# A change to a kernel

A Trainium2 kernel in Tile. Each change is traced through the code before it is run; then its result is given, and at the end why.

## The inputs

From the reference program:

~~~python
D_MODEL = 1024
BATCH = 1
SEQ = 1024
DEPTH = 1
N_M = 4
HD_M = 128
MW = N_M * HD_M
MLSTM_CHUNK = 128
CONV_W = 5
N_A = 4
HD_A = 64
AW = N_A * 2 * HD_A
D_MIX = MW + AW
Q_BLOCK = 128
REL_BUCKETS = 32
REL_MAX_DIST = 128
D_FF = 4 * D_MODEL
EPS = 1e-6
C_QK_M = 0
C_V_M = 2 * MW
C_O_M = 3 * MW
C_G = 4 * MW
C_Q_A = C_G + 4 * N_M
C_K_A = C_Q_A + AW
C_V_A = C_K_A + AW
D_IN = C_V_A + AW
kernel_name = 'hybrid_mlstm_diffattn_block'
_drawn_inputs = setup_inputs
def setup_inputs(seed: int = 0) -> dict:
    key = jax.random.key(seed)
    ks = jax.random.split(key, 20)
    f32 = jnp.float32
    nrm = lambda k, s, sc: jax.random.normal(k, s, f32) * sc
    forget_base = jnp.array([0.0, 1.0, 0.0, 1.0], f32)[:, None] * jnp.linspace(3.0, 6.0, N_M, dtype=f32)[None, :]
    return {
        'x': nrm(ks[0], (BATCH, SEQ, D_MODEL), 1.0),
        'norm1_g': 1.0 + nrm(ks[1], (DEPTH, D_MODEL), 0.02),
        'w_in': nrm(ks[2], (DEPTH, D_MODEL, D_IN), D_MODEL ** -0.5),
        'conv_w': nrm(ks[3], (DEPTH, CONV_W, 2 * MW), CONV_W ** -0.5),
        'conv_b': nrm(ks[4], (DEPTH, 2 * MW), 0.01),
        'gate_b': forget_base[None] + nrm(ks[5], (DEPTH, 4, N_M), 0.1),
        'mlstm_norm_g': 1.0 + nrm(ks[6], (DEPTH, MW), 0.02),
        'q_norm_g': 1.0 + nrm(ks[7], (DEPTH, HD_A), 0.02),
        'k_norm_g': 1.0 + nrm(ks[8], (DEPTH, HD_A), 0.02),
        'lambdas': nrm(ks[9], (DEPTH, 4, HD_A), 0.1),
        'diff_norm_g': 1.0 + nrm(ks[10], (DEPTH, AW), 0.02),
        'rel_bias': nrm(ks[11], (REL_BUCKETS, N_A), 0.5),
        'w_out': nrm(ks[12], (DEPTH, D_MIX, D_MODEL), D_MIX ** -0.5),
        'norm2_g': 1.0 + nrm(ks[13], (DEPTH, D_MODEL), 0.02),
        'w_ff1': nrm(ks[14], (DEPTH, D_MODEL, D_FF), D_MODEL ** -0.5),
        'w_ff2': nrm(ks[15], (DEPTH, D_FF, D_MODEL), D_FF ** -0.5),
    }
def setup_inputs(seed=0):
    import zlib
    import numpy as np
    out = dict(_drawn_inputs(seed))
    spreads = {}
    factors = {'conv_b': 8.0,
     'mlstm_norm_g': 7.942,
     'q_norm_g': 5.437,
     'k_norm_g': 5.831,
     'lambdas': 5.165,
     'diff_norm_g': 5.466,
     'norm2_g': 3.322}
    for name, (base, spread) in spreads.items():
        noise = np.random.default_rng([zlib.crc32(name.encode()), seed]).standard_normal(out[name].shape)
        drawn = base * np.exp(spread * noise) if base else spread * noise
        out[name] = __import__('jax').numpy.asarray(drawn.astype(out[name].dtype))
    for name, factor in factors.items():
        out[name] = (out[name] * factor).astype(out[name].dtype)
    return out
~~~

## The kernel

This version passes the check below. Parts that the changes do not touch are left out, as marked.

~~~python
import heapq
import math
from contextlib import ExitStack, nullcontext
import concourse.bass as bass
import concourse.tile as tile
from concourse import mybir
from concourse._compat import with_exitstack
from concourse.masks import make_identity
F32 = mybir.dt.float32
F32R = mybir.dt.float32r
AF = mybir.ActivationFunctionType
ALU = mybir.AluOpType
PSUM = bass.MemoryType.PSUM
P = 128
S = 1024
D = 1024
KT = D // P
NC = S // P
NH = 4
HB = 512
# ... lines 21 to 26 left out
NTOE = 1408
V_G1 = 0
V_CW = 8
V_CB = 48
V_MG = 56
V_DG = 60
V_G2 = 64
V_QG = 72
V_KG = 73
V_GI = 74
V_GF = 75
# ... lines 38 to 43 stand in the diff
    const = ctx.enter_context(tc.tile_pool(reuse_waits="tile", name="const", bufs=1))
    m_dram = tc.dram_tile([64, P], F32, name="m_dram")
    sc_dram = tc.dram_tile([64, P], F32, name="sc_dram")
    dec_dram = tc.dram_tile([64, 1], F32, name="dec_dram")
    bt_dram = tc.dram_tile([NH, 2048], F32, name="bt_dram")
    r_dram = tc.dram_tile([NC, P], F32, name="r_dram")
    vm_dram = tc.dram_tile([NC, P, 512], F32, name="vm_dram")
    va_dram = tc.dram_tile([NC, P, 512], F32, name="va_dram")
    k_dram = [[tc.dram_tile([P, 2, HB], F32, name=f"k_dram{h}{g}") for g in range(2)] for h in range(NH)]
    q_dram = [[tc.dram_tile([P, 2, HB], F32, name=f"q_dram{h}{g}") for g in range(2)] for h in range(NH)]
    mf_dram = [[tc.dram_tile([P, HB], F32, name=f"mf_dram{h}{g}") for g in range(2)] for h in range(NH)]
    y_dram = [[tc.dram_tile([P, HB], F32, name=f"y_dram{l}{n}") for n in range(KT)] for l in range(2)]
    x_dram = [tc.dram_tile([P, HB], F32, name=f"x_dram{c}") for c in range(N_FIRST)]
    g_dram = [[tc.dram_tile([2, P, HB], F32, name=f"g_dram{i}_{j}") for j in range(N_PAIR // 2)] for i in range(7)]
# ... lines 58 to 62 left out
    vecs = const.tile([P, V_LM], F32, name="vecs")
    def vcol(i, n=1):
        return vecs[:, i : i + n]
# ... lines 66 to 73 left out
    def parameters():
        nc.vector.tensor_scalar(mg, vcol(V_MG, 4), 0.5 * math.sqrt(P), None, op0=ALU.mult)
        nc.vector.tensor_scalar(dg, vcol(V_DG, 4), math.sqrt(P) * (1.0 - LAM_INIT), None, op0=ALU.mult)
        nc.vector.tensor_scalar(g2, vcol(V_G2, 8), math.sqrt(D), None, op0=ALU.mult)
        nc.vector.tensor_scalar(nqk, vcol(V_QG), vcol(V_KG), -8.0, op0=ALU.mult, op1=ALU.mult)
        for i in range(2):
            l = lam[:, 128 * i : 128 * i + 64]
            nc.vector.tensor_tensor_reduce(
                l, l, lam[:, 128 * i + 64 : 128 * i + 128], 1.0, 0.0, ALU.mult, ALU.add, lms[:, i : i + 1]
# ... lines 83 to 91 left out
    apool = actx.enter_context(tc.tile_pool(reuse_waits="tile", name="apool", bufs=1))
    hhi = [apool.tile([P, S], F32R, name=f"hhi{k}") for k in range(KT)]
    hlo = [apool.tile([P, S], F32R, name=f"hlo{k}") for k in range(KT)]
    rb = apool.tile([P, S], F32, name="rb")
    rcol = apool.tile([P, NC], F32, name="rcol")
    latest = [None]
    copied, earlier = [None], []
    def act(*args, **kw):
        copied[0] = nc.scalar.activation(*args, **kw).ins
    def issued():
        i = earlier[-4] if len(earlier) >= 4 else None
        return tc.issue_after(i) if i is not None else nullcontext()
    loaded = [None]
    def mm3(out, ahi, alo, bhi, blo, start, stop):
        nc.tensor.matmul(out, ahi, bhi, start=start, stop=False)
        nc.tensor.matmul(out, ahi, blo, start=False, stop=False)
        latest[0] = nc.tensor.matmul(out, alo, bhi, start=False, stop=stop).ins
    w2ctx, wctx = ExitStack(), ExitStack()
    wraw = w2ctx.enter_context(tc.tile_pool(reuse_waits="tile", name="wraw", bufs=1))
    for i in range(2):
        wraw.tile([P, 1056], F32, tag="raw", name=f"raw_first{i}", bufs=2)
    wraw.tile([P, 56], F32, name="between")
    wpools, wsize = [], (2176, 2176, 2176, 2048, 2176)
    for name, slots, ctx2 in (("wpool2", (0, 1), w2ctx), ("wpool3", (2, 3, 4), wctx)):
        wpools.append(ctx2.enter_context(tc.tile_pool(reuse_waits="tile", name=name, bufs=1)))
        for i in slots:
            wpools[-1].tile([P, wsize[i]], F32R, tag=f"w{i}", name=f"w_first{i}")
    wturn = [0]
    def w_both(i, name, n=1024):
        w = wpools[0 if i < 2 else 1].tile([P, wsize[i]], F32R, tag=f"w{i}", name=f"w_{name}")
        return w[:, 0:n], w[:, n : 2 * n]
    def w_tiles(name, n=1024):
        i = wturn[0] % (5 if len(wpools) == 2 else 2)
        wturn[0] += 1
        raw = wraw.tile([P, 1056], F32, tag="raw", name=f"raw_{name}", bufs=2)
        return *w_both(i, name, n), raw
    def wstage(name, lo_eng, n=1024):
        hi, lo, raw = w_tiles(name, n)
        def load(src, at, n):
            sl = slice(at, at + n)
            nc.sync.dma_start(raw[:, sl], src[:, sl])
            with issued():
                nc.scalar.activation(hi[:, sl], raw[:, sl], AF.Copy)
            lo_eng.tensor_tensor(lo[:, sl], raw[:, sl], hi[:, sl].bitcast(F32), op=ALU.subtract)
        return hi, lo, load
    def wsplit(src, name, lo_eng=None, n=1024):
        hi, lo, load = wstage(name, lo_eng or nc.gpsimd, n)
        load(src, 0, n)
        return hi[:, 0:n], lo[:, 0:n]
    gctx = ExitStack()
    gp = gctx.enter_context(tc.tile_pool(reuse_waits="tile", name="gates", bufs=1, side="right"))
    kgctx = ExitStack()
    kgp = kgctx.enter_context(tc.tile_pool(reuse_waits="tile", name="kgp", bufs=1, side="right"))
    sctx = ExitStack()
    stp = sctx.enter_context(tc.tile_pool(reuse_waits="tile", name="start", bufs=1, side="right"))
    order = ExitStack()
    order.enter_context(tc.manual_schedule())
    zs = [kgp.tile([P, 4, HB], F32, tag="z0", name="z0"), None]
    with tc.tile_pool(reuse_waits="tile", name="ps0", bufs=1, space=PSUM) as ps0:
        lam = stp.tile([P, 256], F32, name="lam")
        total = stp.tile([P, NC], F32, name="total")
        rpad = stp.tile([P, 32], F32, name="rpad")
# ... lines 154 to 178 stand in the diff
        hs = [hs[:, j] for j in range(4)]
        kt = [wraw.tile([P, 1056], F32, tag="raw", name=f"raw_k{i}", bufs=2) for i in range(2)]
        kr = [kt[j // 2][:, (j % 2) * HB : (j % 2 + 1) * HB] for j in range(4)]
        k1 = wpools[1].tile([P, wsize[4]], F32, tag="w4", name="raw_k1")
# ... lines 183 to 210 stand in the diff
        A12 = [parts_of(4 + j, H1) for j in range(4)]
# ... lines 212 to 381 stand in the diff
        def row_turn():
            nc.vector.tensor_copy(rpad[:, 0:NC], rcol)
            nc.vector.transpose(rrow, rpad)
# ... lines 385 to 411 stand in the diff
    psctxA = ExitStack()
    psA = psctxA.enter_context(tc.tile_pool(reuse_waits="tile", name="psA", bufs=2, space=PSUM))
    pending = []
    rate = [1, 1]
    def step():
        rate[1] += rate[0]
        n = int(rate[1])
        rate[1] -= n
        with tc.issue_after(latest[0]):
            while n > 0 and pending:
# ... lines 422 to 426 left out
    def drain():
        while pending:
# ... lines 429 to 440 left out
    def when(t, f, *args):
        heapq.heappush(table, (t + moved.get(len(made), 0.0), len(made), f, args))
        made.append(t)
    def tick():
        clock[0] += 1
        while table and table[0][0] < clock[0]:
            _, _, f, args = heapq.heappop(table)
            f(*args)
    def proj(src, name):
        earlier.append(copied[0])
        whi, wlo = wsplit(src, name)
        p = psA.tile([P, S], F32, tag="pj", name=f"pj_{name}")
        for half in range(2):
            sl = slice(half * HB, (half + 1) * HB)
            for k in range(KT):
                kk = slice(k * P, (k + 1) * P)
                mm3(p[:, sl], whi[:, kk], wlo[:, kk], hhi[k][:, sl], hlo[k][:, sl], k == 0, k == KT - 1)
# ... lines 458 to 460 left out
    def head_norm(pool, src, z, t, name):
        zt = z
        nc.scalar.activation(zt.rearrange("p (a b) -> p a b", a=src.shape[1]), src, AF.Copy, scale=rcol[:, t : t + 1])
# ... lines 464 to 466 left out
        nc.vector.tensor_reduce(ss, sq, axis=mybir.AxisListType.X, op=ALU.add)
        last = nc.vector.tensor_scalar(ss, ss, 64 * EPS, None, op0=ALU.add)
        rsqrt(ss, ss, 8)
        with tc.issue_after(last.ins):
            norm_end()
        z8 = zt.rearrange("p (a b) -> p a b", b=64)
        ends.append(lambda: nc.vector.tensor_tensor(z8, z8, ss[:, :, None].to_broadcast([P, 8, 64]), op=ALU.mult))
# ... lines 474 to 477 left out
    def head_turn(pool, tag, bufs, z, g, is_q):
        dst = q_dram if is_q else k_dram
# ... lines 480 to 484 left out
        for h in range(NH):
# ... lines 486 to 488 left out
            tags = tag.split()
            zz = pool.tile([P, 2, HB], F32, tag=tags[h % len(tags)], name=f"zz{is_q}{g}{h}", bufs=bufs).bitcast(F32R)
            if is_q:
                pr = p.rearrange("p (b t) -> p b t", t=P)[:, :, ::-1]
                zv = zz.rearrange("p i (b t) -> p i b t", t=P)
                act(zv[:, 0], pr, AF.Copy, scale=nqk)
                nc.vector.scalar_tensor_tensor(
                    zv[:, 1], pr, nqk, zv[:, 0].bitcast(F32), op0=ALU.mult, op1=ALU.subtract
                )
            else:
                act(zz[:, 0], p, AF.Copy)
                nc.vector.tensor_tensor(zz[:, 1], p, zz[:, 0].bitcast(F32), op=ALU.subtract)
            nc.scalar.dma_start(dst[h][g], zz.bitcast(F32))
# ... lines 502 to 504 left out
    def distance_bias():
# ... lines 506 to 509 left out
        for b, first, end in _buckets():
            nc.vector.tensor_scalar(
                bt[:, first:end], rt[:, b : b + 1].to_broadcast([NH, end - first]), -1.0, None, op0=ALU.mult
            )
        nc.scalar.dma_start(bt_dram, bt)
    def key_norm(t):
        zt = zs[t // 4][:, t % 4]
        sq = kgp.tile([P, 8, 64], F32, tag="zsq", name=f"zsqk{t}", bufs=2)
        nc.scalar.activation(sq.rearrange("p a b -> p (a b)"), zt, AF.Square, scale=rcol[:, t : t + 1])
# ... lines 519 to 525 left out
        def end():
# ... lines 527 to 539 left out
        nc.scalar.activation(w, w, AF.Exp, scale=-1.0)
# ... lines 541 to 566 left out
        for (rows, _), at in zip(dirs, (P - 1, 0)):
# ... lines 568 to 607 left out
        for (rows, _), at in zip(dirs, (P - 1, 0)):
# ... lines 609 to 620 left out
        for i, (src, dst) in enumerate(((u, ucol), (ws, wcol), (fl, fcol))):
# ... lines 622 to 625 left out
    kgp2 = zz2ctx.enter_context(tc.tile_pool(reuse_waits="tile", name="kgp2", bufs=1, side="right"))
# ... lines 627 to 629 left out
    zs.append(kgp2.tile([P, 4, HB], F32, name="z2"))
    z1 = gp.tile([P, 4, HB], F32, tag="z1", name="z1")
# ... lines 632 to 634 left out
    for t in range(NC):
        if t < NC - 1:
# ... lines 637 to 642 left out
            for n, (k, a, j) in enumerate((k, a, j) for k, a in blocks for j in range(2)):
                tt = slice(a * P, (a + 1) * P)
                hi, lo, _ = wqg[k // 2]
# ... lines 646 to 673 left out
    mpool = mpctx.enter_context(tc.tile_pool(reuse_waits="tile", name="mpool", bufs=1, side="right"))
# ... lines 675 to 692 left out
    W, PJ = {}, {4: pj0}
# ... lines 694 to 699 left out
    W[0], W[1] = ahead[1], ahead[2]
    def w_room(x):
        W[x] = w_tiles(f"c{x}" if x < 8 else f"va{x - 8}")
        nc.sync.dma_start(W[x][2][:, 0:1024], w_c[x] if x < 8 else w_va[x - 8])
    def w_hi(x):
        hi, _, raw = W[x]
        act(hi[:, 0:1024], raw[:, 0:1024], AF.Copy)
    def w_lo(x):
        hi, lo, raw = W[x]
        nc.gpsimd.tensor_tensor(lo[:, 0:1024], raw[:, 0:1024], hi[:, 0:1024].bitcast(F32), op=ALU.subtract)
    late = 0
    for t, x in need:
# ... lines 712 to 715 left out
        first = t + max(x - 8, 0) - 0.6
# ... lines 717 to 719 left out
    def g_room(h):
        raw = wraw.tile([P, 1056], F32, tag="raw", name=f"raw_o{h}", bufs=2)
        hi, lo = w_both(h, f"o{h}")
        gate_w[h][0] = hi, lo, raw
        nc.sync.dma_start(raw[:, 0:1024], w_c[8 + h])
    def g_hi(h):
        hi, _, raw = gate_w[h][0]
        act(hi[:, 0:1024], raw[:, 0:1024], AF.Copy)
    def g_lo(h):
        hi, lo, raw = gate_w[h][0]
# ... lines 730 to 756 left out
        def values():
            V["va"] = va = mpool.tile([P, NC, 129], F32, tag="va", name=f"va{h}", bufs=2)
            nc.gpsimd.memset(va[:, :, 128:129], 1.0)
            nc.sync.dma_start(va[:, :, 0:128], vm_dram[:, :, h * P : (h + 1) * P].rearrange("c p v -> p c v"))
        def load(g):
            V["e", g] = mpool.tile([P, 2, HB], F32, tag="e", name=f"e{h}{g}", bufs=2)
            V["qs", g] = mpool.tile([P, 2, HB], F32, tag="qs", name=f"qs{h}{g}", bufs=2)
            for src, dst in ((m_dram, V["e", g]), (sc_dram, V["qs", g])):
                nc.sync.dma_start(
                    dst,
                    bass.AP(
                        tensor=src.tensor, offset=src.offset + (h * 8 + 4 * g) * P,
                        ap=[[0, P], [32 * P, 2], [1, HB]],
                    ),
                )
# ... lines 772 to 789 left out
            V["kt", g] = kt = mpool.tile([P, 2, HB], F32, tag="ktw", name=f"kt{h}{g}", bufs=2)
# ... lines 791 to 831 left out
        def scaled(g):
            qs = V["qs", g]
            nc.vector.tensor_tensor(
                qs, q[0][:, None, g * HB : (g + 1) * HB].to_broadcast([P, 2, HB]), qs, op=ALU.mult
            )
# ... lines 837 to 839 left out
                V["to", g] = mpool.tile([P, 4, 2, 129], F32, tag="to", name=f"to{h}{g}", bufs=2)
# ... lines 841 to 914 left out
        nc.scalar.activation(vt, p, AF.Copy, scale=rcol[:, t : t + 1])
# ... lines 916 to 919 left out
        turn = [(j, k, range(3)) for k in range(KT) for j in range(2)]
# ... lines 921 to 947 left out
        for half in range(2):
# ... lines 949 to 977 left out
    for tag, bufs in (("pl", 2), ("pav", 1), ("pw", 1)):
# ... lines 979 to 981 left out
    items = []
    for half in range(2):
# ... lines 984 to 990 left out
        h, half, hd = it.h, it.half, it.head
# ... lines 992 to 997 left out
        first = h * 2048 + 128 * (4 - 4 * half)
        nc.sync.dma_start(hd.toe, bass.AP(tensor=bt_dram.tensor, offset=bt_dram.offset + first, ap=[[1, P], [1, NTOE]]))
    def att_load_v(it):
        h, half, hd = it.h, it.half, it.head
# ... lines 1002 to 1039 left out
        it.ats[j2] = at = tpool.tile([P, HB], F32, tag="at", name=f"at{it.qb}{it.h}{j2}", bufs=4)
# ... lines 1041 to 1058 left out
        h, half = items[0].h, items[0].half
# ... lines 1060 to 1091 left out
    A = dict(
        G0=-0.05, G1=0.219, E0=0.984, E1=1.396, W=1.626, A0=2.667, A1=2.819, C0=2.714, C1=2.824, P=3.534, SQ=3.666,
        RS=3.676, ON=3.783, TU=4.131, TH=4.141, TL=4.177, LD=-2.901, LV=-1.095, PF=-4, PS=1.015, PE=0.388, PT=1.671,
        PB=1.957, PW=-3.566, PH=-2.613, PL=-1.973, PX=-0.258, SW=15.195, OF=18.423, OS=0.979, OE=0.323, OQ=0.587,
        OA=1.385, OW=-3.888, OH=-2.551, OL=-2.267, HF=34.3, HS=0.375, LM=33, HE=0.3, HQ=0.415, HA=0.425, HW=-1.4,
        HH=-0.861, HL=-0.4, HX=-3.083, S2=35.3, N0=36.2, N1=36.9, XN=37.278, XD=0.78, XH=1.108, XL=1.118, WN=37.523,
# ... lines 1098 to 1100 left out
    def split_ahead(tiles, src, lo_eng, t, pre, floor=-99.0):
        T = {}
        def room():
            T[0] = tiles()
            nc.sync.dma_start(T[0][2][:, 0:1024], src)
        def hi():
            act(T[0][0][:, 0:1024], T[0][2][:, 0:1024], AF.Copy)
        def lo():
            h, l, raw = T[0]
            lo_eng.tensor_tensor(l[:, 0:1024], raw[:, 0:1024], h[:, 0:1024].bitcast(F32), op=ALU.subtract)
# ... lines 1111 to 1115 left out
    def gate_pieces():
        w_at = [A["PF"] + 4 * h * A["PS"] for h in range(NH)]
        for h in range(NH):
            T = gate_w[h] if h < 2 else split_ahead(lambda h=h: w_tiles(f"o{h}"), w_c[8 + h], nc.gpsimd, w_at[h], "P")
# ... lines 1120 to 1122 left out
        sl = slice(g * HB, (g + 1) * HB)
# ... lines 1124 to 1131 left out
        def room():
            V["mf"] = spool.tile([P, HB], F32, tag="mf", name=f"mfo{h}{g}")
            nc.sync.dma_start(V["mf"], mf_dram[h][g])
# ... lines 1135 to 1165 left out
    def w_out(n, half=0):
        raw = opool.tile([P, 1024], F32, tag="raw", name=f"raw_wo{half}{n}", bufs=2)
        hi = opool.tile([P, 1024], F32R, tag="woh", name=f"hi_wo{half}{n}", bufs=3)
        return hi, opool.tile([P, 1024], F32R, tag="wol", name=f"lo_wo{half}{n}", bufs=3), raw
    def first_half():
        sl = slice(0, HB)
# ... lines 1172 to 1184 left out
        def add():
            if n == 0:
                acc[0] = opool.tile([P, HB], F32, tag="yacc", name="yacc0")
            nc.vector.tensor_tensor(y[0][n], V["p"], y[0][n], op=ALU.add)
# ... lines 1189 to 1230 left out
        hi, lo, _ = V["w"][0]
# ... lines 1232 to 1264 left out
        for p, first, end in parts_at[n]:
# ... lines 1266 to 1271 left out
    def run(until):
        while table and table[0][0] < until:
            _, _, f, args = heapq.heappop(table)
            f(*args)
# ... lines 1276 to 1283 left out
    yq.append([y1pool.tile([P, 2, HB], F32, tag=f"y1_{j}", name=f"y1_{j}") for j in range(KT // 2)])
    y.append([yq[1][n // 2][:, n % 2] for n in range(KT)])
    def parts(pool, name, shape, tag=None, bufs=1):
        return [pool.tile(shape, F32R, tag=f"{tag or name}{x}", name=f"{name}{x}", bufs=bufs) for x in "hl"]
    def cut_hi(dst, src, idx=slice(None)):
        nc.scalar.activation(dst[0][idx], src, AF.Copy)
    def cut_lo(dst, src, idx=slice(None)):
        nc.vector.tensor_tensor(dst[1][idx], src, dst[0][idx].bitcast(F32), op=ALU.subtract)
# ... lines 1292 to 1347 left out
    bank = {}
    def product(p, wf, wi, i, start, stop):
        for k in range(4):
            kt = slice(k * P, (k + 1) * P)
            wh, wl = (x[wi][:, kt] for x in wf)
            xh, xl = (x[:, k] for x in xf[i])
            go = start and k == 0
            nc.tensor.matmul(p, wh, xh, start=go, stop=False, skip_group_check=True)
            nc.tensor.matmul(p, wh, xl, start=False, stop=False, skip_group_check=True)
            nc.tensor.matmul(p, wl, xh, start=False, stop=stop and k == 3, skip_group_check=True)
# ... lines 1358 to 1361 left out
        bank[c, x] = psF.tile([P, HB], F32, tag=f"q{q}", name=f"m{c}_{x}")
        return bank[c, x]
    at = lambda i: (slice(None), i)
# ... lines 1365 to 1389 left out
    t1, tv, tw, sq1, sq2, gs1, gs2 = {}, {}, {}, {}, {}, {}, {}
    sub, add = ALU.subtract, ALU.add
    def mlp_tile(tag, c, bufs=1):
        return mpool2.tile([P, HB], F32, tag=tag, name=f"{tag}_{c}", bufs=bufs)
    def store(i, c, src, eng=nc.sync):
        eng.dma_start(g_dram[i - 1][c // 2][c % 2], src)
    def relu2(t, src=None, to=None):
# ... lines 1397 to 1401 left out
        t1[c] = mlp_tile("x1", c, 2)
# ... lines 1403 to 1412 left out
        t1[c] = mlp_tile("x1", f"b{c}", 2)
# ... lines 1414 to 1561 left out
    za, zs, zd, zt = [None] * NJ, [None] * NJ, [None] * NJ, {}
# ... lines 1563 to 1571 left out
    def z_tile(name, tag, bufs=1, pool="z"):
# ... lines 1573 to 1580 left out
        zs[j] = z_load(z_tile(f"zs{j}", f"zs{j}"), j, 1, 0)
# ... lines 1582 to 1635 left out
        for q, eng in enumerate((nc.scalar, nc.sync)):
# ... lines 1637 to 1640 left out
    def room(d, n, name, tag):
        if n % 2 == 0:
            t = y1pool.tile([P, 2, HB], F32, tag=f"y1_{tag + n // 2}", name=f"{name}{n}")
            d[n], d[n + 1] = t[:, 0], t[:, 1]
# ... lines 1645 to 1699 left out
    for _, _, f, args in sorted(table, key=lambda x: x[:2]):
# ... lines 1701 to 1704 left out
    first = [1, 2, 3, 4, 5, 6, 7, 8, 12, 16, 23, 32, 46, 64, 91]
# ... lines 1706 to 1730 left out
    vec = np.zeros((P, V_N), np.float32)
# ... lines 1732 to 1744 left out
    ins = {
        "xT": np.ascontiguousarray(np.asarray(x)[0].T).reshape(KT, P, S),
        "xR": np.ascontiguousarray(np.asarray(x)[0]).reshape(NC, P, D),
        "w_v": block(w[:, 1024:1536]),
        "w_k": block(w[:, 2576:3088]),
        "w_c": ctile(cols),
# ... lines 1751 to 1759 left out
    arrays, args = {}, []
# ... lines 1761 to 1769 left out
~~~

## The check

Each version is built for the chip and then run in the instruction-level simulator with its race detector on. The run must end, and the outputs must be finite and agree with the reference within bounds. A version can fail by a data race, a semaphore race, a deadlock, NaN or inf, wrong values, a read of memory that it has not written, or a refusal by the build. The simulator fills memory that was never written with NaN and refuses most reads of bytes that still belong to an earlier tile. Tile gives a tile its slot at its first write; tiles of one tag take their slots in the order in which the code first writes them, while other ready work may be reordered; a deadlock over slots is found when the kernel is built.

## Change 1, to the kernel above

~~~diff
--- before.py
+++ after.py
@@ -38,6 +38,73 @@
 V_LM = 76
 V_N = V_LM + 256
 N_HALF = 528
+class Plan:
+    def __init__(self):
+        self.jobs = []
+    def job(self, how, reads, writes, due=None):
+        self.jobs.append([how, reads, writes, due])
+    def run(self):
+        jobs, n = self.jobs, len(self.jobs)
+        before = [set() for _ in jobs]
+        after = [set() for _ in jobs]
+        writer, readers, pe = {}, {}, None
+        for i, (how, reads, writes, _) in enumerate(jobs):
+            for r in reads:
+                if r in writer:
+                    before[i].add(writer[r])
+            for w in writes:
+                before[i].update(readers.get(w, ()))
+                if w in writer:
+                    before[i].add(writer[w])
+            for r in reads:
+                readers.setdefault(r, set()).add(i)
+            for w in writes:
+                writer[w], readers[w] = i, set()
+            if "PE" in how:
+                before[i].update(() if pe is None else (pe,))
+                pe = i
+            before[i].discard(i)
+            for k in before[i]:
+                after[k].add(i)
+        def cost(how):
+            return min(3.0 + c[0] / 380 if e in ("SP", "POOL") else c[0] + (0.3 if e == "PE" else 0.12) for e, c in how.items())
+        latest, at = [None] * n, {}
+        k = 0
+        for i, (how, *_) in enumerate(jobs):
+            if "PE" in how:
+                at[i] = 4.9 + 0.682 * k
+                k += 1
+        for i in reversed(range(n)):
+            how, _, _, due = jobs[i]
+            t = min([latest[k] for k in after[i]] + [200.0 if due is None else due]) - cost(how)
+            latest[i] = min(t, at.get(i, t))
+        free = dict.fromkeys(("PE", "ACT", "DVE", "SP", "POOL", "NO"), 0.8)
+        dma, end, left, out = 0.8, {}, set(range(n)), []
+        while left:
+            best = []
+            for i in left:
+                if any(k not in end for k in before[i]):
+                    continue
+                ready = max([end[k] for k in before[i]] + [0.0])
+                for e, (c, f) in jobs[i][0].items():
+                    start = max(ready, free[e])
+                    best.append((start, latest[i], i, e, c, f))
+            first = min(x[0] for x in best)
+            near = [x for x in best if x[0] <= first + 0.2]
+            i = min(near, key=lambda x: (x[1], x[2]))[2]
+            start, _, i, e, c, f = min((x for x in best if x[2] == i), key=lambda x: x[0] + (x[4] if x[3] in ("ACT", "DVE") else 0))
+            if e in ("SP", "POOL"):
+                free[e] = start + (0.45 if e == "SP" else 0.7)
+                dma = max(dma, free[e] + 1.4) + c / (380 if e == "SP" else 200)
+                end[i] = dma + 0.6
+            else:
+                free[e] = start + c
+                end[i] = start + c + (0.3 if e == "PE" else 0.12 if e != "NO" else 0.0)
+            left.remove(i)
+            out.append((start, len(out), f))
+        self.end = max(end.values())
+        for _, _, f in sorted(out, key=lambda x: x[:2]):
+            f()
 @with_exitstack
 def hybrid_block_kernel(ctx: ExitStack, tc: tile.TileContext, xT, xR, w_v, w_k, w_c, w_va, w_qg, w_o, w_1, w_2, vec, rel, outT):
     nc = tc.nc
@@ -154,25 +221,20 @@
         rrow = stp.tile([P, 32], F32, name="rrow")
         H1, H2 = slice(0, HB), slice(HB, S)
         sub, add, mult = ALU.subtract, ALU.add, ALU.mult
-        jobs = []
-        def at(t, f, *args, **kw):
-            jobs.append((t, len(jobs), f, args, kw))
-        G = 0.682
-        T0 = 4.7
-        def pe(p, i):
-            return T0 + G * (16 * p + i)
-        def load(dst, s, eng=nc.sync):
-            eng.dma_start(dst, s)
+        plan = Plan()
+        job = plan.job
         def half(tag, name):
             return stp.tile([P, HB], F32, tag=tag, name=name)
         def two(tag, name, dt=F32):
             return [stp.tile([P, 2, HB], dt, tag=f"{tag}{i}", name=f"{name}{i}") for i in range(2)]
         def each(x):
             return [x[j // 2][:, j % 2] for j in range(4)]
+        def flat(x):
+            return x.rearrange("p a b -> p (a b)")
         x12, x21 = ([half(f"{g}{j}", f"xt{g}{j}") for j in range(4)] for g in ("xc", "xb"))
         x11, x22 = each(two("xa", "xta")), each(two("xd", "xtd"))
         v1 = two("v", "xtv")
-        v1j = each(v1)
+        n1 = each(v1)
         sb = [stp.tile([P, 2, HB], F32R, tag=f"s{j}", name=f"sums{j}") for j in range(4)]
         stp.tile([P, 32], F32, name="above")
         hs = gp.tile([P, 4, HB], F32, tag="z1", name="hs")
@@ -183,28 +245,50 @@
         k1 = [k1[:, j * HB : (j + 1) * HB] for j in range(4)]
         X = [ps0.tile([P, HB], F32, tag=f"x{t}", name=f"pv{t}") for t in range(4)]
         Z = [None] * 4
+        g1 = [vcol(V_G1 + k) for k in range(KT)]
         def src(w, j):
             return w[j // 2][:, (j % 2) * HB : (j % 2 + 1) * HB]
-        load(kr[0], src(w_k, 0), nc.scalar)
+        nc.scalar.dma_start(kr[0], src(w_k, 0))
         for _ in range(9):
             nc.tensor.matmul(X[0][:, 0:P], ones, ones, start=True, stop=True)
         nc.scalar.activation(mhalf, ones[:, 0:16], AF.Copy, scale=-0.5)
-        load(vecs[:, 0:V_CW], vec[:, 0:V_CW])
-        for j in range(4):
-            load(x11[j], xT[j][:, H1])
-            if j > 0:
-                load(kr[j], src(w_k, j))
-        for j in range(4):
-            load(x12[j], xT[4 + j][:, H1])
-            load(k1[j], src(w_k[2:], j))
-        for j in range(4):
-            load(x21[j], xT[j][:, H2])
-            load(x22[j], xT[4 + j][:, H2])
-        for i in range(2):
-            load(v1[i].rearrange("p a b -> p (a b)"), w_v[2 + i])
-        load(vecs[:, V_CW:], vec[:, V_CW:V_LM])
-        load(lam, vec[:, V_LM:])
-        g1 = [vcol(V_G1 + k) for k in range(KT)]
+        def load(reads, writes, f, kb=256, due=None):
+            job({"SP": (kb, f)}, reads, writes, due)
+        def add_in(reads, writes, dst, x, kb=512):
+            job({"POOL": (kb, lambda: nc.gpsimd.dma_start(dst(), x(), accum_op=add))}, reads + writes, writes)
+        def dma(dst, x):
+            return lambda: nc.sync.dma_start(dst, x)
+        def on_dve(d, f, reads, writes, due=None):
+            job({"DVE": (d, f)}, reads, writes, due)
+        def on_act(d, f, reads, writes, due=None):
+            job({"ACT": (d, f)}, reads, writes, due)
+        def hi(dst, x, reads, writes, g=None, both=True, d=1.0):
+            def a():
+                nc.scalar.activation(dst()[0], x(), AF.Copy, scale=1.0 if g is None else g)
+            def v():
+                if g is None:
+                    nc.vector.tensor_copy(dst()[0], x())
+                else:
+                    nc.vector.tensor_scalar(dst()[0], x(), g, None, op0=mult)
+            how = {"ACT": ((0.63 if g is None else 0.72) * d, a)}
+            if both:
+                how["DVE"] = ((0.44 if g is None else 0.5) * d, v)
+            job(how, reads, writes)
+        def lo(dst, x, reads, writes, g=None, d=1.0):
+            def f():
+                h, l = dst()[:2]
+                if g is None:
+                    nc.vector.tensor_tensor(l, x(), h.bitcast(F32), op=sub)
+                else:
+                    nc.vector.scalar_tensor_tensor(l, x(), g, h.bitcast(F32), op0=mult, op1=sub)
+            on_dve((0.7 if g is None else 0.76) * d, f, reads, writes)
+        def split(dst, x, at, name, g=None, both=True):
+            hi(dst, x, [at], [name + "h"], g, both)
+            lo(dst, x, [at, name + "h"], [name + "l"], g)
+        def mul_add(out, x, g, y, reads, writes, op=add):
+            on_dve(0.76, lambda: nc.vector.scalar_tensor_tensor(out, x, g, y, op0=mult, op1=op), reads, writes)
+        def scaled(out, x, g, reads, writes):
+            on_dve(0.5, lambda: nc.vector.tensor_scalar(out, x, g, None, op0=mult), reads, writes)
         def parts_of(k, cols):
             return hhi[k][:, cols], hlo[k][:, cols]
         A11 = [parts_of(j, H1) for j in range(4)]
@@ -212,170 +296,179 @@
         A21 = [parts_of(j, H2) for j in range(4)]
         A22 = [parts_of(4 + j, H2) for j in range(4)]
         SB = [(x[:, 0], x[:, 1]) for x in sb]
-        def pair(slot, name):
-            h, l = w_both(slot, name)
-            return [(h[:, i * HB : (i + 1) * HB], l[:, i * HB : (i + 1) * HB]) for i in range(2)]
         W = {}
-        def room(name, i, slot):
-            W.setdefault(name, [None] * 4)[2 * i : 2 * i + 2] = pair(slot, f"{name}_{i}")
-        def hi(dst, x, g=None):
-            if g is None:
-                nc.scalar.activation(dst[0], x, AF.Copy)
-            else:
-                nc.scalar.activation(dst[0], x, AF.Copy, scale=g)
-        def lo(dst, x):
-            nc.vector.tensor_tensor(dst[1], x, dst[0].bitcast(F32), op=sub)
-        def lo_g(dst, x, g):
-            nc.vector.scalar_tensor_tensor(dst[1], x, g, dst[0].bitcast(F32), op0=mult, op1=sub)
-        def whi(name, j, x):
-            hi(W[name][j], x)
-        def whi_v(name, j, x):
-            nc.vector.tensor_copy(W[name][j][0], x)
-        def wlo(name, j, x):
-            lo(W[name][j], x)
-        def mul_add(out, x, g, y, op=add):
-            nc.vector.scalar_tensor_tensor(out, x, g, y, op0=mult, op1=op)
-        def scaled(out, x, g):
-            nc.vector.tensor_scalar(out, x, g, None, op0=mult)
-        def add_in(dst, s):
-            nc.gpsimd.dma_start(dst, s, accum_op=add)
-        for i in range(2):
-            at(0, room, "k0", i, i)
-            at(0, room, "k1", i, 2 + i)
-        for j in range(4):
-            t = 4.0 + 1.4 * j
-            at(t, hi, A11[j], x11[j], g1[j])
-            at(t - 0.1, whi_v if j == 0 else whi, "k0", j, kr[j])
-            at(t + 0.6, lo_g, A11[j], x11[j], g1[j])
-            at(t + 0.7, wlo, "k0", j, kr[j])
-            at(t + 0.8, scaled, kr[j], kr[j], -1.0)
-            at(t + 1.5, add_in, kr[j], src(w_v, j))
-            t = 10.0 + 1.4 * j
-            at(t, hi, A12[j], x12[j], g1[4 + j])
-            at(t + 0.1, whi, "k1", j, k1[j])
-            at(t + 0.6, lo_g, A12[j], x12[j], g1[4 + j])
-            at(t + 0.7, wlo, "k1", j, k1[j])
-        at(16.05, room, "t1", 0, 0)
-        at(16.05, room, "t1", 1, 1)
-        n1 = v1j
-        for j in range(4):
-            t = 18.0 + 2.2 * j
-            at(t - 1.0, scaled, hs[j], x22[j], g1[4 + j])
-            at(t - 0.3, mul_add, hs[j], x21[j], g1[j], hs[j])
-            at(t + 0.5, hi, SB[j], hs[j])
-            at(t + 0.6, whi, "t1", j, kr[j])
-            at(t + 1.1, lo, SB[j], hs[j])
-            at(t + 1.2, wlo, "t1", j, kr[j])
-            at(t + 0.9, scaled, n1[j], v1j[j], -1.0)
-            at(29.0 + 1.0 * j, hi, A22[j], x22[j], g1[4 + j])
-            at(35.5 + 0.8 * j, lo_g, A22[j], x22[j], g1[4 + j])
-        for i in range(2):
-            at(26.4 + 2 * i, add_in, kt[i][:, 0:S], v1[i].rearrange("p a b -> p (a b)"))
-            at(31.0 + i, add_in, v1[i].rearrange("p a b -> p (a b)"), w_v[i])
-        for j in range(4):
-            at(28.0 + 1.4 * j, mul_add, hs[j], x11[j], g1[j], hs[j], sub)
-            at(28.8 + 1.4 * j, hi, A21[j], hs[j])
-            at(29.5 + 1.4 * j, lo, A21[j], hs[j])
-        at(26.95, room, "t2", 0, 2)
-        at(26.95, room, "t2", 1, 3)
-        for j in range(4):
-            at(31.5 + 1.4 * j, whi, "t2", j, kr[j])
-            at(32.3 + 1.4 * j, wlo, "t2", j, kr[j])
-        for i in range(2):
-            at(38.4 + i, add_in, kt[i][:, 0:S], w_k[2 + i])
-        for i in range(2):
-            at(37.7, room, "t3", i, (4, 0)[i])
-        d = x21
-        for j in range(4):
-            at(38.8 + 0.8 * j, lambda j=j: nc.vector.tensor_tensor(d[j], x21[j], x11[j], op=sub))
-            at(39.5 + 1.3 * j, hi, SB[j], d[j], g1[j])
-            at(42.0 + 1.4 * j, lo_g, SB[j], d[j], g1[j])
-            at(39.9 + 1.4 * j, whi, "t3", j, n1[j])
-            at(42.6 + 1.4 * j, wlo, "t3", j, n1[j])
-            at(49.0 + 0.8 * j, mul_add, x12[j], x12[j], g1[4 + j], hs[j])
-        v1b, x21b = [None] * 2, [None] * 4
-        def load_v1(i):
-            v1b[i] = stp.tile([P, 2, HB], F32, tag=f"xd{i}", name=f"xtw{i}")
-            load(v1b[i].rearrange("p a b -> p (a b)"), w_v[2 + i])
-        def v1p(j):
-            return v1b[j // 2][:, j % 2]
-        def load_x21(j):
-            x21b[j] = half(f"xb{j}", f"xtx{j}")
-            load(x21b[j], xT[j][:, H2])
-        for i in range(2):
-            at(39.0 + i, load_v1, i)
-            at((37.8, 48.7)[i], room, "v1", i, 1 + i)
-            at((54.2, 54.2)[i], room, "t4", i, (4, 3)[i])
-        for j in range(4):
-            at((43.5, 50.0)[j // 2] + 0.8 * (j % 2), lambda j=j: whi("v1", j, v1p(j)))
-            at((48.2, 52.0)[j // 2] + 0.8 * (j % 2), lambda j=j: wlo("v1", j, v1p(j)))
-            at(52.0 + 1.0 * j, hi, A21[j], x12[j])
-            at(53.0 + 1.0 * j, lo, A21[j], x12[j])
-            at(58.0 + 1.2 * j, whi, "t4", j, kr[j])
-            at(59.5 + 1.2 * j, wlo, "t4", j, kr[j])
-            at(50.5 + 0.1 * j, load_x21, j)
-            at(pe(6, 0) + 0.7 * j, lambda j=j: hi(A21[j], x21b[j], g1[j]))
-            at(pe(6, 0) + 0.7 * j + 0.6, lambda j=j: lo_g(A21[j], x21b[j], g1[j]))
+        def room(name, slots):
+            for i, slot in enumerate(slots):
+                def f(i=i, slot=slot):
+                    h, l = w_both(slot, f"{name}_{i}")
+                    for y in range(2):
+                        sl = slice(y * HB, (y + 1) * HB)
+                        W[name, 2 * i + y] = h[:, sl], l[:, sl]
+                job({"NO": (0.0, f)}, [], [f"w{slot}{y}{x}" for y in range(2) for x in "hl"])
+        def wat(slots, j):
+            return f"w{slots[j // 2]}{j % 2}"
+        def wsplit2(name, slots, j, x, at):
+            split(lambda: W[name, j], x, at, wat(slots, j))
         def bank(t):
             Z[t] = ps0.tile([P, HB], F32, tag=f"z{t}", name=f"pvz{t}")
-        def product(out, a, b, j, t, start, stop):
-            tt = slice(t * P, (t + 1) * P)
-            (ah, al), (bh, bl) = a[j], b[j]
-            o = out[t]
-            for n, (x, y) in enumerate(((ah, bh), (ah, bl), (al, bh))):
-                latest[0] = nc.tensor.matmul(
-                    o, x[:, tt], y, start=start and j == 0 and n == 0, stop=stop and j == 3 and n == 2,
-                    skip_group_check=True,
-                ).ins
         turn = [(i // 4, i % 4) for i in range(8)] + [(2 + m % 2, m // 2) for m in range(8)]
-        plan = (
-            (X, A11, "k0", True, False), (Z, A12, "k1", True, True), (Z, SB, "t1", True, False),
-            (X, A21, "t2", False, False), (X, SB, "t3", False, False), (Z, A21, "v1", False, True),
-            (X, A22, "t4", False, True),
-        )
-        for p, (out, a, b, start, stop) in enumerate(plan):
-            for i, (j, t) in enumerate(turn):
-                if out is Z and start and j == 0:
-                    at(pe(p, i) - 0.001, bank, t)
-                at(pe(p, i), lambda *z: product(z[0], z[1], W[z[2]], *z[3:]), out, a, b, j, t, start, stop)
+        def product(to, a, an, name, slots, start, stop):
+            for j, t in turn:
+                if to == "Z" and start and j == 0:
+                    job({"NO": (0.0, lambda t=t: bank(t))}, [], [f"Z{t}"])
+                def f(j=j, t=t):
+                    tt = slice(t * P, (t + 1) * P)
+                    (ah, al), (bh, bl) = a[j], W[name, j]
+                    o = (X if to == "X" else Z)[t]
+                    for n, (x, y) in enumerate(((ah, bh), (ah, bl), (al, bh))):
+                        latest[0] = nc.tensor.matmul(
+                            o, x[:, tt], y, start=start and j == 0 and n == 0, stop=stop and j == 3 and n == 2,
+                            skip_group_check=True,
+                        ).ins
+                w = wat(slots, j)
+                ab = [f"{to}{t}"]
+                job({"PE": (0.682, f)}, [f"{an}{j}h", f"{an}{j}l", w + "h", w + "l"] + ([] if start and j == 0 else ab), ab)
+        load([], ["vecs"], dma(vecs[:, 0:V_CW], vec[:, 0:V_CW]), 4)
+        for j in range(4):
+            load([], [f"p{j}"], dma(x11[j], xT[j][:, H1]))
+            if j > 0:
+                load([], [f"kr{j}"], dma(kr[j], src(w_k, j)))
+        for j in range(4):
+            load([], [f"q{j}"], dma(x12[j], xT[4 + j][:, H1]))
+            load([], [f"k1{j}"], dma(k1[j], src(w_k[2:], j)))
+        for j in range(4):
+            load([], [f"r{j}"], dma(x21[j], xT[j][:, H2]))
+            load([], [f"t{j}"], dma(x22[j], xT[4 + j][:, H2]))
+        for i in range(2):
+            load([], [f"n{2 * i}", f"n{2 * i + 1}"], dma(flat(v1[i]), w_v[2 + i]), 512)
+        load([], ["vecs2"], dma(vecs[:, V_CW:], vec[:, V_CW:V_LM]), 34)
+        load([], ["lam"], dma(lam, vec[:, V_LM:]), 128)
+        K0, K1, T1, T2, T3, V1, T4 = (0, 1), (2, 3), (0, 1), (2, 3), (4, 0), (1, 2), (4, 3)
+        room("k0", K0)
+        room("k1", K1)
+        for j in range(4):
+            split(lambda j=j: A11[j], lambda j=j: x11[j], f"p{j}", f"A{j}", g1[j], False)
+            wsplit2("k0", K0, j, lambda j=j: kr[j], f"kr{j}")
+        product("X", A11, "A", "k0", K0, True, False)
+        for j in range(4):
+            split(lambda j=j: A12[j], lambda j=j: x12[j], f"q{j}", f"B{j}", g1[4 + j], False)
+            wsplit2("k1", K1, j, lambda j=j: k1[j], f"k1{j}")
+            job({"NO": (0.0, lambda: None)}, [f"k1{j}"], [f"w4{j // 2}h", f"w4{j // 2}l"])
+        for t in range(4):
+            on_act(0.62, lambda t=t: nc.scalar.activation(zs[0][:, t], X[t], AF.Copy), [f"X{t}"], [f"z0{t}"])
+        product("Z", A12, "B", "k1", K1, True, True)
+        for t in range(4):
+            on_dve(0.69, lambda t=t: nc.vector.tensor_tensor(zs[0][:, t], Z[t], zs[0][:, t], op=add),
+                   [f"Z{t}", f"z0{t}"], [f"z0{t}"])
+        for j in range(4):
+            scaled(kr[j], kr[j], -1.0, [f"kr{j}"], [f"kr{j}"])
+            add_in([], [f"kr{j}"], lambda j=j: kr[j], lambda j=j: src(w_v, j), 256)
+            scaled(hs[j], x22[j], g1[4 + j], [f"t{j}", "vecs"], [f"h{j}"])
+            mul_add(hs[j], x21[j], g1[j], hs[j], [f"r{j}", f"h{j}"], [f"h{j}"])
+        room("t1", T1)
+        for j in range(4):
+            split(lambda j=j: SB[j], lambda j=j: hs[j], f"h{j}", f"S{j}")
+            wsplit2("t1", T1, j, lambda j=j: kr[j], f"kr{j}")
+        product("Z", SB, "S", "t1", T1, True, False)
+        for j in range(4):
+            mul_add(hs[j], x11[j], g1[j], hs[j], [f"p{j}", f"h{j}"], [f"h{j}"], sub)
+            scaled(n1[j], n1[j], -1.0, [f"n{j}"], [f"n{j}"])
+        for i in range(2):
+            n, k = [f"n{2 * i}", f"n{2 * i + 1}"], [f"kr{2 * i}", f"kr{2 * i + 1}"]
+            add_in(n, k, lambda i=i: kt[i][:, 0:S], lambda i=i: flat(v1[i]))
+            add_in([], n, lambda i=i: flat(v1[i]), lambda i=i: w_v[i])
+        room("t2", T2)
+        for j in range(4):
+            split(lambda j=j: A21[j], lambda j=j: hs[j], f"h{j}", f"C{j}")
+            wsplit2("t2", T2, j, lambda j=j: kr[j], f"kr{j}")
+        for i in range(2):
+            add_in([], [f"kr{2 * i}", f"kr{2 * i + 1}"], lambda i=i: kt[i][:, 0:S], lambda i=i: w_k[2 + i])
+        product("X", A21, "C", "t2", T2, False, False)
         u2 = []
         def keep(t):
             if t == 0:
                 u2.append(kgp.tile([P, 4, HB], F32, tag="z1", name="u2"))
             nc.scalar.activation(u2[0][:, t], X[t], AF.Copy)
-        vr = {}
+        for t in range(4):
+            on_act(0.62, lambda t=t: keep(t), [f"X{t}", "u2"] if t else [f"X{t}"], ["u2"] if t == 0 else [f"u2{t}"])
+        for j in range(4):
+            on_dve(0.7, lambda j=j: nc.vector.tensor_tensor(x21[j], x21[j], x11[j], op=sub), [f"r{j}", f"p{j}"], [f"r{j}"])
+            split(lambda j=j: A22[j], lambda j=j: x22[j], f"t{j}", f"D{j}", g1[4 + j])
+        room("t3", T3)
+        for j in range(4):
+            split(lambda j=j: SB[j], lambda j=j: x21[j], f"r{j}", f"S{j}", g1[j])
+            wsplit2("t3", T3, j, lambda j=j: n1[j], f"n{j}")
+        product("X", SB, "S", "t3", T3, False, False)
+        vr, v1b, x21b, xr, wqg = {}, {}, {}, {}, {}
         def keep3(t):
-            vr[4 + t] = half(f"xc{t}", f"vr{4 + t}")
+            if t % 2 == 0:
+                x = stp.tile([P, 2, HB], F32, tag=f"v{t // 2}", name=f"vr{4 + t}")
+                vr[4 + t], vr[5 + t] = x[:, 0], x[:, 1]
             nc.scalar.activation(vr[4 + t], X[t], AF.Copy)
+        for t in range(4):
+            on_act(0.62, lambda t=t: keep3(t), [f"X{t}"], [f"n{t}", f"n{t + 1}"] if t % 2 == 0 else [f"n{t}"])
+            on_dve(0.69, lambda t=t: nc.vector.tensor_tensor(vr[4 + t], Z[t], vr[4 + t], op=add), [f"Z{t}", f"n{t}"], [f"n{t}"])
+        for j in range(4):
+            mul_add(x12[j], x12[j], g1[4 + j], hs[j], [f"q{j}", f"h{j}"], [f"q{j}"])
+        def load_v1(i):
+            x = v1b[i] = stp.tile([P, 2, HB], F32, tag=f"xd{i}", name=f"xtw{i}")
+            nc.sync.dma_start(flat(x), w_v[2 + i])
+        def v1p(j):
+            return v1b[j // 2][:, j % 2]
+        for i in range(2):
+            load([], [f"t{2 * i}", f"t{2 * i + 1}"], lambda i=i: load_v1(i), 512)
+        room("v1", V1)
+        for j in range(4):
+            split(lambda j=j: A21[j], lambda j=j: x12[j], f"q{j}", f"C{j}")
+            wsplit2("v1", V1, j, lambda j=j: v1p(j), f"t{j}")
+        product("Z", A21, "C", "v1", V1, False, True)
         def values(t):
             if t % 2 == 0:
                 x = stp.tile([P, 2, HB], F32, tag=f"xd{t // 2}", name=f"vr{t}")
                 vr[t], vr[t + 1] = x[:, 0], x[:, 1]
             nc.vector.tensor_tensor(vr[t], Z[t], u2[0][:, t], op=add)
-        def values_out(t):
-            nc.scalar.activation(vr[t], vr[t], AF.Copy, scale=rcol[:, t : t + 1])
-            nc.scalar.dma_start(vm_dram[t], vr[t])
+        for t in range(4):
+            on_dve(0.69, lambda t=t: values(t), [f"Z{t}", "u2", f"u2{t}"], [f"t{t}", f"t{t + 1}"] if t % 2 == 0 else [f"t{t}"])
+        room("t4", T4)
+        for j in range(4):
+            wsplit2("t4", T4, j, lambda j=j: kr[j], f"kr{j}")
+        product("X", A22, "D", "t4", T4, False, True)
+        def load_x21(j):
+            x21b[j] = half(f"xb{j}", f"xtx{j}")
+            nc.sync.dma_start(x21b[j], xT[j][:, H2])
         def keys_out(t):
             if t == 0:
                 zs[1] = kgp.tile([P, 4, HB], F32, tag="z1", name="z1")
             nc.scalar.activation(zs[1][:, t], X[t], AF.Copy)
+        end = 4.9 + 0.682 * 112
+        for j in range(4):
+            load([], [f"r{j}"], lambda j=j: load_x21(j))
+            split(lambda j=j: A21[j], lambda j=j: x21b[j], f"r{j}", f"C{j}", g1[j])
         for t in range(4):
-            e = lambda p, t=t: pe(p, 9.9 + 2 * t) + 0.3
-            at(e(0), lambda t=t: nc.scalar.activation(zs[0][:, t], X[t], AF.Copy))
-            at(e(1), lambda t=t: nc.vector.tensor_tensor(zs[0][:, t], Z[t], zs[0][:, t], op=add))
-            at(e(3), keep, t)
-            at(e(4), keep3, t)
-            at(e(4) + 0.7, lambda t=t: nc.vector.tensor_tensor(vr[4 + t], Z[t], vr[4 + t], op=add))
-            at(e(5), values, t)
-            at(67.0 + 0.8 * t, values_out, 4 + t)
-            at(e(5) + 3.0, values_out, t)
-            at(e(6), keys_out, t)
-        xr = {}
+            w = ["u2"] + [f"u2{i}" for i in range(1, 4)]
+            on_act(0.62, lambda t=t: keys_out(t), [f"X{t}", "z1"] if t else [f"X{t}"], ["z1"] + w if t == 0 else [f"z1{t}"], end)
+        def query_room(i, slot):
+            h, l = (x.rearrange("p (i n) -> p i n", i=2)[:, :, 544 - N_HALF :] for x in w_both(slot, f"qa{i}", 1088))
+            raw = wraw.tile([P, 1056], F32, tag="raw", name=f"raw_qa{i}", bufs=2)
+            raw = raw.rearrange("p (i n) -> p i n", i=2)
+            nc.sync.dma_start(raw, w_qg[i].rearrange("p (i n) -> p i n", i=2))
+            wqg[i] = h, l, raw
+        for i, slot in enumerate((0, 1, 2, 4)):
+            y = i % 2
+            k = [f"kr{2 * y}", f"kr{2 * y + 1}"]
+            load([], [f"w{slot}{y}{x}" for y in range(2) for x in "hl"] + k, lambda i=i, slot=slot: query_room(i, slot), 528)
+            hi(lambda i=i: wqg[i], lambda i=i: wqg[i][2], k, [f"Q{i}h"], d=1.73)
+            on_dve(1.26, lambda i=i: nc.vector.tensor_tensor(wqg[i][1], wqg[i][2], wqg[i][0].bitcast(F32), op=sub),
+                   k + [f"Q{i}h"], [f"Q{i}l"], end + 1.36 * i)
         def row_load(t):
             xr[t] = stp.tile([P, 2, HB], F32, tag=f"xa{t % 2}", name=f"xr{t}")
-            load(xr[t].rearrange("p a b -> p (a b)"), xR[t])
+            nc.sync.dma_start(flat(xr[t]), xR[t])
         def row_square(t):
             nc.scalar.activation(xr[t], xr[t], AF.Square, accum_out=total[:, t : t + 1])
+        for t in range(NC):
+            y = 2 * (t % 2)
+            load([], [f"p{y}", f"p{y + 1}"], lambda t=t: row_load(t), 512)
+            on_act(1.25, lambda t=t: row_square(t), [f"p{y}", f"p{y + 1}"], [f"p{y}", f"p{y + 1}", f"total{t}"], 58.0 + 2 * t)
         def row_factor():
             nc.vector.tensor_scalar(rcol, total, 1.0 / D, EPS, op0=mult, op1=add)
             rsqrt(rcol, rcol, NC)
@@ -385,27 +478,18 @@
             for g in range(4):
                 nc.gpsimd.dma_start(r_dram[:, 32 * g : 32 * g + 32], rrow[32 * g : 32 * g + NC, :])
             nc.gpsimd.dma_start(rb, bass.AP(tensor=r_dram.tensor, offset=r_dram.offset, ap=[[0, P], [1, S]]))
-        at(15.0, nc.gpsimd.memset, rpad, 0.0)
-        at(47.5, parameters)
-        for t in range(NC):
-            at(41.3 + 2.6 * t, row_load, t)
-            at(44.0 + 2.6 * t, row_square, t)
-        at(63.0, row_factor)
-        at(65.5, row_turn)
-        wqg = {}
-        def query_room(i, slot):
-            h, l = (x.rearrange("p (i n) -> p i n", i=2)[:, :, 544 - N_HALF :] for x in w_both(slot, f"qa{i}", 1088))
-            raw = wraw.tile([P, 1056], F32, tag="raw", name=f"raw_qa{i}", bufs=2)
-            raw = raw.rearrange("p (i n) -> p i n", i=2)
-            load(raw, w_qg[i].rearrange("p (i n) -> p i n", i=2))
-            wqg[i] = h, l, raw
-        for i, (slot, t1, t2) in enumerate(((0, 67.3, 70.2), (1, 67.4, 71.6), (2, 72.9, 74.6), (4, 76.0, 77.4))):
-            at(t1, query_room, i, slot)
-            at(t2, lambda i=i: hi(wqg[i], wqg[i][2]))
-            at(t2 + 1.2, lambda i=i: lo(wqg[i], wqg[i][2]))
-        for _, _, f, args, kw in sorted(jobs, key=lambda x: x[:2]):
-            f(*args, **kw)
+        nc.gpsimd.memset(rpad, 0.0)
+        on_dve(2.0, parameters, ["vecs2", "lam"], ["param"], 70.0)
+        on_dve(2.0, row_factor, [f"total{t}" for t in range(NC)], ["rcol"], 76.0)
+        on_dve(0.5, row_turn, ["rcol"], ["rb"], 80.0)
+        plan.run()
         order.close()
+    for n, t in enumerate((4, 5, 6, 7, 0, 1, 2, 3)):
+        if n % 2 == 0:
+            nc.scalar.activation(vr[t], vr[t], AF.Copy, scale=rcol[:, t : t + 1])
+        else:
+            nc.vector.tensor_scalar(vr[t], vr[t], rcol[:, t : t + 1], None, op0=ALU.mult)
+        nc.sync.dma_start(vm_dram[t], vr[t])
     sctx.close()
     mctx = ExitStack()
     psM = mctx.enter_context(tc.tile_pool(reuse_waits="tile", name="psM", bufs=2, space=PSUM))
~~~

### Trace

1. Hunks in order.
 - Hunk 1 adds the host-side class `Plan`: a job list, an edge builder over string names, a cost model, and a sort that decides emission order.
 - Hunk 2 replaces the `at`/`pe`/`load` helpers by `plan.job`, and adds `flat` and `n1`.
 - Hunk 3 issues `kr[0]` directly, drops the immediate issue of the other loads, and adds `load`, `add_in`, `hi`, `lo`, `split`, `mul_add` and `scaled` as jobs.
 - Hunk 4 re-expresses the seven products, the weight slots w0 to w4, banks X0-3 and Z0-3, the tags xa/xb/xc/xd/v/s/z1, the `vr` placement, the row loads and the query weights.
 - Hunk 5 puts `rpad`'s memset before the plan, adds `parameters`, `row_factor` and `row_turn` as jobs, and moves the `vm_dram` stores after `order.close()`, half of them scaled on VectorE and all stored from sync.

2. How order is made. `plan.run()` ends with `for _, _, f in sorted(out, key=lambda x: x[:2]): f()`. Instructions are traced in order of simulated start, under `manual_schedule()`. Tile derives its dependencies from that order, so a write traced after its reader becomes a write-after-read. Only the declared names keep a producer ahead of its consumer. Each real read therefore has to be compared with its declared list.

3. `vecs`. The write is `load([], ["vecs"], dma(vecs[:, 0:V_CW], vec[:, 0:V_CW]), 4)`. The old code issued this load at once, before any timed job; now it is a job. The real readers use `g1 = [vcol(V_G1 + k) ...]`, columns 0 to 7. The first is `split(lambda j=j: A11[j], lambda j=j: x11[j], f"p{j}", f"A{j}", g1[j], False)`. `split` calls `hi(dst, x, [at], ...)` with `at = "p0"`, and `lo(dst, x, [at, name + "h"], ...)`. Neither declares "vecs". `mul_add(hs[j], x21[j], ...)` declares r and h. The only declaration is `scaled(hs[j], x22[j], g1[4 + j], [f"t{j}", "vecs"], ...)`. The question is whether the load still sorts first, being job 0.

4. Priority of the loads. All sync loads of untouched names have empty `before`, so their starts are equal, `free["SP"]`. Among `near` the choice is `min(near, key=lambda x: (x[1], x[2]))`: smallest `latest`, with the index only as tie-break. Job 0 therefore has no privilege.

5. Values of `latest`. PE jobs are chained, each costing 0.682 + 0.3 = 0.982, against a spacing of 0.682 in `at`. The backward pass is therefore governed by the chain. The final PE job (index 111) must leave room for `keys_out` at `end` = 4.9 + 0.682·112 = 81.28: 81.28 − 0.74 − 0.98 = 79.56. Then L(i) = 79.56 − 0.982·(111 − i): L(0) = −29.4, L(16) = −13.7, L(25) = −4.9, L(32) = 2.0.
 - p0: L(0) − lo 0.88 − hi 0.84 − load 3.67 = −34.8.
 - Latest-needed q3, first used at product 1, index 25: −4.9 − 1.72 − 3.67 = −10.3.
 - k13: −4.9 − 0.82 − 0.56 − 3.67 = −9.9.
 - vecs: from T1's j = 0 at L(32): 2.0 − lo 0.82 − hi 0.56 − mul_add 0.88 − scaled 0.62 − load 3.01 = −3.9.
 So p0-3, kr1-3, q0-3 and k10-3, fifteen loads, all outrank vecs. With the uncorrected `at` values instead of the chain, vecs would sit at 20.8 against at most 16.9 for the fifteen: the same ranking.

6. Could another edge pull vecs earlier? `after` of the vecs job holds only the four `scaled(hs[j])` jobs. Their successors are the h chain, needed first at index 32, and the write-after-read by `load_v1` on t, which is needed only for V1 at index 80. Neither is tighter. "vecs2" is a different name and adds no edge.

7. Starts. p0 has the lowest `latest` among the sync loads and starts at 0.8. `free` becomes 1.25, `dma` = max(0.8, 2.65) + 256/380 = 3.32, and the end is 3.92. The hi of A11[0] is ACT only (`both=False`). ACT has little before it: kr[0]'s hi prefers VectorE, since 0.8 + 0.44 is less than 0.8 + 0.63. So A11[0]'s activation starts at about 3.92. vecs starts no sooner than 0.8 + 15·0.45 = 7.55. In the sorted list `nc.scalar.activation(dst()[0], x(), AF.Copy, scale=g1[0])` is traced several places before the DMA that fills `vecs[:, 0:8]`, and so is its `lo`.

8. Does another printed line fill those bytes earlier? `vecs = const.tile([P, V_LM], F32, name="vecs")` only makes the tile, and `vecs[:, V_CW:]` covers other columns. The old version filled columns 0 to 7 with exactly the load that became the job. Lines 66 to 73 are left out, but nothing printed suggests a second fill. The per-partition scale operand is thus read with no earlier write, and Tile can only make the later DMA wait for that read.

9. Remaining places, briefly.
 - `vr` 4 to 7 move to tags v0 and v1. `keep3(0)` declares n0 and n1, and t3's splits read n before it, so the order holds.
 - Two accumulation groups per bank: product "t1" restarts Z through `bank(t)`, declared on Z{t}, which the zs[0] adds read. X's t2 carries `start=False`. In order.
 - `hi` for the query weights offers VectorE `tensor_copy` from SBUF to SBUF, which is legal.
 - `keys_out(0)` declares u2 and u21 to u23 as writes, so z1 follows `values`.
 - `nc.vector.tensor_scalar(vr[t], vr[t], rcol[...], None, op0=ALU.mult)` is an in-place multiply by a [P, 1] scalar, which the VectorE page of the Trainium skill allows. `rcol` is declared by `row_factor`, and the stores follow the whole plan.
 - `row_square` overwrites xr in place under its p names, after the x11 readers. In order.

10. Weighing. The gain columns are read by ScalarE and VectorE ahead of their only printed load, and the order is fixed by deterministic arithmetic at trace time, so every schedule meets it. The forecast is a read of unwritten memory, caught at the read or when the tile has no slot yet. A NaN carried onward, or a build that sticks on the missing first write, is a weaker alternative naming of the same fault.

Verdict before the run: it reads memory that it has not written, or goes out of bounds (chance of passing: 6 in 100).

### Result

The version read memory that it had not written, or went out of bounds.

~~~text
RuntimeError: Attempt to read data for sbuf tensor vecs_184 (id: 8) accessed memory that's uninitialized
~~~

## Trying a fix

Steps 3 and 7 found it: `vecs_184` is read by the scaled `hi` jobs, which never declare "vecs". That name belongs in `hi`; `lo` and `mul_add` follow through declared names. The same slip: the `k1` hand-over to `w4` is not ordered after the splits reading `k1`.

~~~diff
--- before.py
+++ after.py
@@ -274,5 +274,5 @@
             if both:
                 how["DVE"] = ((0.44 if g is None else 0.5) * d, v)
-            job(how, reads, writes)
+            job(how, reads + ([] if g is None else ["vecs"]), writes)
         def lo(dst, x, reads, writes, g=None, d=1.0):
             def f():
@@ -354,5 +354,5 @@
             split(lambda j=j: A12[j], lambda j=j: x12[j], f"q{j}", f"B{j}", g1[4 + j], False)
             wsplit2("k1", K1, j, lambda j=j: k1[j], f"k1{j}")
-            job({"NO": (0.0, lambda: None)}, [f"k1{j}"], [f"w4{j // 2}h", f"w4{j // 2}l"])
+            job({"NO": (0.0, lambda: None)}, [], [f"k1{j}", f"w4{j // 2}h", f"w4{j // 2}l"])
         for t in range(4):
             on_act(0.62, lambda t=t: nc.scalar.activation(zs[0][:, t], X[t], AF.Copy), [f"X{t}"], [f"z0{t}"])
~~~

Every scaled `hi` now starts after the end of the `vecs` load, so the sorted trace puts the load first; `lo` needs the `hi` result and `mul_add` needs `hs`. The second line puts the `w4` hand-over behind the last `k1` read. No tile or byte is added. The remaining risk is a fault hidden until now, such as the order in which the `raw_qa` tiles take the two `raw` slots. Chance of passing: 77 in 100.

The patched version passed the check.

The run confirms that the `hi` edge removes the uninitialized read; the patched version was not run on a chip. It cures the fault and gives up nothing of the change beyond the early sync turns that other loads had before `vecs`. The `k1` line was not tested alone, so no fault there is proven. `lo` and `mul_add` could also name "vecs", so that their order rests on no other job.

## Why change 1 failed

The rule comes from the code: emission follows `sorted(out, ...)`, and only declared names hold a producer ahead of its consumer. The earlier kernel needed no such name, because it issued this load at once, before any timed job.

Two more loads outrank the fill besides the fifteen counted: t0 (-4.6) and r0 (-3.95), so in the plan it starts near 8.45. On a chip (not run) the scale would be whatever SBUF held, so the program itself is wrong, beyond a checker's objection.

The trace in hindsight. Steps 3, 5 and 7 decided it and hold: the undeclared gain reads, the ranking of the loads, and the activation placed before the fill. Step 8 could not look for a second fill in left-out lines 66 to 73; the failing run bears out that none came first. Step 10's alternatives, a NaN or a stuck build, did not occur. Step 9 did not look at the `k1` hand-over to `w4`, and no run shows a fault from it.

To carry over. When immediate loads become jobs ordered only by declared names, compare every job's real operands, per-partition scale columns included, with its declared reads, and compute where an under-declared load lands in the order.
